# A change to a kernel

A Trainium2 kernel in Tile. Each change is traced through the code before it is run; then its result is given, and at the end why.

## The inputs

From the reference program:

~~~python
D_MODEL = 1024
BATCH = 1
SEQ = 512
DEPTH = 1
HEAD_DIM = 64
MOBA_HEADS = 8
NSA_HEADS = 8
NSA_GROUPS = 2
NSA_HPG = NSA_HEADS // NSA_GROUPS
N_HEADS_TOTAL = MOBA_HEADS + NSA_HEADS
MOBA_WIDTH = MOBA_HEADS * HEAD_DIM
NSA_WIDTH = NSA_HEADS * HEAD_DIM
NSA_KV_WIDTH = NSA_GROUPS * HEAD_DIM
MOBA_BLOCK = 256
MOBA_TOPK = 3
CMP_LEN = 32
CMP_STRIDE = 16
CMP_HIDDEN = 256
SEL_BLOCK = 64
SEL_TOPN = 16
WINDOW = 512
NUM_BUCKETS = 32
MAX_DISTANCE = 1024
Q_CHUNK = 64
EPS = 1e-6
NEG = -1e30
BIG = 1e30
SPLIT_SIZES = (MOBA_WIDTH, MOBA_WIDTH, MOBA_WIDTH, MOBA_WIDTH, NSA_WIDTH, NSA_KV_WIDTH, NSA_KV_WIDTH, NSA_KV_WIDTH, NSA_KV_WIDTH, NSA_KV_WIDTH, NSA_KV_WIDTH, 3 * NSA_HEADS, NSA_WIDTH, 2 * D_MODEL)
IN_WIDTH = sum(SPLIT_SIZES)
kernel_name = 'hybrid_moba_nsa_gated_block'
_drawn_inputs = setup_inputs
def setup_inputs(seed: int = 0) -> dict:
    key = jax.random.key(seed)
    ks = jax.random.split(key, 19)
    def normal(k, shape, s):
        return jax.random.normal(k, shape, jnp.float32) * s
    def gain(k, shape):
        return 1.0 + 0.1 * jax.random.normal(k, shape, jnp.float32)
    L = DEPTH
    flat = CMP_LEN * HEAD_DIM
    return {
        'x': normal(ks[0], (BATCH, SEQ, D_MODEL), 1.0),
        'norm_w': gain(ks[1], (L, D_MODEL)),
        'w_in': normal(ks[2], (L, D_MODEL, IN_WIDTH), D_MODEL ** -0.5),
        'q_norm_a': gain(ks[3], (L, HEAD_DIM)),
        'k_norm_a': gain(ks[4], (L, HEAD_DIM)),
        'q_norm_b': gain(ks[5], (L, HEAD_DIM)),
        'k_norm_cmp': gain(ks[6], (L, HEAD_DIM)),
        'k_norm_sel': gain(ks[7], (L, HEAD_DIM)),
        'k_norm_win': gain(ks[8], (L, HEAD_DIM)),
        'cmp_pos_k': normal(ks[9], (L, CMP_LEN, HEAD_DIM), 0.1),
        'cmp_w1_k': normal(ks[10], (L, flat, CMP_HIDDEN), flat ** -0.5),
        'cmp_w2_k': normal(ks[11], (L, CMP_HIDDEN, HEAD_DIM), CMP_HIDDEN ** -0.5),
        'cmp_pos_v': normal(ks[12], (L, CMP_LEN, HEAD_DIM), 0.1),
        'cmp_w1_v': normal(ks[13], (L, flat, CMP_HIDDEN), flat ** -0.5),
        'cmp_w2_v': normal(ks[14], (L, CMP_HIDDEN, HEAD_DIM), CMP_HIDDEN ** -0.5),
        'rel_bias': normal(ks[15], (NUM_BUCKETS, N_HEADS_TOTAL), 0.5),
        'w_branch_a': normal(ks[16], (L, MOBA_WIDTH, D_MODEL), MOBA_WIDTH ** -0.5),
        'w_branch_b': normal(ks[17], (L, NSA_WIDTH, D_MODEL), NSA_WIDTH ** -0.5),
        'w_out': normal(ks[18], (L, D_MODEL, D_MODEL), D_MODEL ** -0.5),
    }
def setup_inputs(seed=0):
    import zlib
    import numpy as np
    out = dict(_drawn_inputs(seed))
    spreads = {}
    factors = {'norm_w': 3.103,
     'q_norm_a': 8.0,
     'k_norm_a': 8.0,
     'q_norm_b': 8.0,
     'k_norm_cmp': 8.0,
     'k_norm_sel': 8.0,
     'k_norm_win': 8.0,
     'cmp_pos_k': 8.0,
     'cmp_pos_v': 7.002}
    for name, (base, spread) in spreads.items():
        noise = np.random.default_rng([zlib.crc32(name.encode()), seed]).standard_normal(out[name].shape)
        drawn = base * np.exp(spread * noise) if base else spread * noise
        out[name] = jnp.asarray(drawn.astype(out[name].dtype))
    for name, factor in factors.items():
        out[name] = (out[name] * factor).astype(out[name].dtype)
    return out
~~~

## The kernel

This version passes the check below.

~~~python
from contextlib import ExitStack
import numpy as np
import concourse.bass as bass
import concourse.tile as tile
from concourse import mybir
from concourse._compat import with_exitstack
F32 = mybir.dt.float32
F32R = mybir.dt.float32r
AF = mybir.ActivationFunctionType
ALU = mybir.AluOpType
AX = mybir.AxisListType
S = 512
D = 1024
DH = 64
P = 128
NT = S // P
KT = D // P
NEG = -1e30
EPS = 1e-6
TW = 640
C32 = 32
CMPH = 256
COFF, NCST = {}, 0
for _n, _w in (("ident", P), ("ii", DH), ("cmask", NT * C32), ("rowv", NT), ("hmask", 4), ("pos", 32), ("w2", 256)):
    COFF[_n] = (NCST, _w)
    NCST += _w
POFF = [0, 128, 384, 768]
WT = 560
NATT = 26
NST = 11
NRAW = 6
RATIO = 1.1
QA, KA_, VA, ZA, QB, KC, VC, KSL, VSL, KWN, VWN, GB, ZB, GM = (
    0, 512, 1024, 1536, 2048, 2560, 2688, 2816, 2944, 3072, 3200, 3328, 3352, 3864)
def tok_pieces():
    r = lambda a, n: list(range(a, a + n))
    d = {f"qk{p}": r(QA + 128 * p, 128) + r(KA_ + 128 * p, 128) for p in range(4)}
    d.update({f"v{i}": r(VA + 256 * i, 256) for i in range(2)})
    d.update({f"qb{i}": r(QB + 256 * i, 256) for i in range(2)})
    d["kb"] = r(KSL, 128) + r(KWN, 128) + r(GB, 24)
    d["vb"] = r(VSL, 128) + r(VWN, 128)
    return d
def chan_pieces():
    out = {"kc": KC, "vc": VC}
    for j in range(4):
        out[f"za{j}"] = ZA + 128 * j
        out[f"zb{j}"] = ZB + 128 * j
    for j in range(16):
        out[f"gm{j}"] = GM + 128 * j
    return out
def tok_layout():
    lay, n = {}, 0
    for name, cols in tok_pieces().items():
        lay[name] = (n, KT // 2, len(cols))
        n += KT // 2
    return lay, n
@with_exitstack
def hybrid_kernel(ctx: ExitStack, tc: tile.TileContext, x, norm_w, wtok, wchan, gains, w1,
                  relone, wbr, wout, consts, out):
    nc = tc.nc
    cp = ctx.enter_context(tc.tile_pool(name="cp", bufs=1))
    wp = ctx.enter_context(tc.tile_pool(name="wp", bufs=6))
    pg = ctx.enter_context(tc.tile_pool(name="pg", bufs=2, space=bass.MemoryType.PSUM))
    pss = ctx.enter_context(tc.tile_pool(name="pss", bufs=2, space=bass.MemoryType.PSUM))
    pst = ctx.enter_context(tc.tile_pool(name="pst", bufs=2, space=bass.MemoryType.PSUM))
    pso = ctx.enter_context(tc.tile_pool(name="pso", bufs=1, space=bass.MemoryType.PSUM))
    psm = ctx.enter_context(tc.tile_pool(name="psm", bufs=1, space=bass.MemoryType.PSUM))
    drp = ctx.enter_context(tc.tile_pool(name="drp", bufs=1, space=bass.MemoryType.DRAM))
    ctx.enter_context(tc.manual_schedule(engines={mybir.EngineType.PE}))
    uid = [0]
    def nm(s):
        uid[0] += 1
        return f"{s}{uid[0]}"
    hi_engine = [0]
    def load_w(src, n, engines="PAP"):
        raw = wp.tile([P, WT], F32, name=nm("wr"), tag="wraw", bufs=NRAW)
        nc.sync.dma_start(out=raw[:, :n], in_=src)
        hi = wp.tile([P, WT], F32R, name=nm("wh"), tag="whi")
        lo = wp.tile([P, WT], F32R, name=nm("wl"), tag="wlo")
        e = engines[hi_engine[0] % len(engines)]
        hi_engine[0] += 1
        if e == "P":
            nc.gpsimd.tensor_scalar(hi[:, :n], raw[:, :n], 1.0, 1.0, op0=ALU.mult, op1=ALU.mult)
        elif e == "A":
            nc.scalar.copy(hi[:, :n], raw[:, :n])
        else:
            nc.vector.tensor_copy(hi[:, :n], raw[:, :n])
        nc.vector.tensor_sub(lo[:, :n], raw[:, :n], hi[:, :n].bitcast(F32))
        return hi, lo
    def load_ws(srcs, n, w, engines="PAP"):
        r = []
        for src in srcs:
            hi, lo = load_w(src, n, engines)
            r += [(hi[:, k:k + w], lo[:, k:k + w]) for k in range(0, n, w)]
        return r
    def mm3(dst, sts, mvs):
        n = len(sts)
        cost = dst.shape[-1] * 0.4217 * 3
        for k in range(n):
            (sh, sl), (mh, ml) = sts[k], mvs[k]
            nc.tensor.matmul(dst, sh, mh, start=(k == 0), stop=False)
            nc.tensor.matmul(dst, sh, ml, start=False, stop=False)
            nc.tensor.matmul(dst, sl, mh, start=False, stop=(k == n - 1))
            yield cost
    hh = cp.tile([P, KT, S], F32R, name="hh")
    hl = cp.tile([P, KT, S], F32R, name="hl")
    mhalf = cp.tile([P, 8], F32, name="mhalf")
    nc.gpsimd.memset(mhalf, -0.5)
    cst = cp.tile([P, NCST], F32, name="cst")
    gn = cp.tile([P, 6, DH], F32, name="gn")
    rel = cp.tile([32, 16], F32, name="rel")
    identr = cp.tile([P, P], F32R, name="identr")
    def cview(name):
        o, n = COFF[name]
        return cst[:, o:o + n]
    ident = cview("ident")
    ii = cview("ii")
    cmask = cview("cmask").rearrange("p (b c) -> p b c", b=NT)
    rowv = cview("rowv")
    hmask = cview("hmask")
    pos = cview("pos").rearrange("p (k i) -> p k i", k=2)
    w2t = cview("w2").rearrange("p (k a d) -> p k a d", k=2, a=2)
    def rsqrt_mean(dst, ss, n, w, parts=P):
        nc.vector.tensor_scalar(ss, ss, 1.0 / n, EPS, op0=ALU.mult, op1=ALU.add)
        nc.gpsimd.tensor_tensor(dst, ss, mhalf[:parts, :w], op=ALU.pow)
    ap_ = ctx.enter_context(tc.tile_pool(name="att", bufs=NATT))
    sp = ctx.enter_context(tc.tile_pool(name="sp", bufs=2))
    def att(name, dt=F32R):
        return ap_.tile([P, 512], dt, name=nm(name), tag="a")
    xts = [[att("x", F32) for _ in range(2)] for _ in range(NT)]
    def load_x(t):
        for i in range(2):
            nc.sync.dma_start(out=xts[t][i], in_=x[t * P:(t + 1) * P, i * 512:(i + 1) * 512])
    load_x(0)
    nc.sync.dma_start(out=ident, in_=consts[:, :P])
    nw = sp.tile([P, D], F32, name="nw", tag="P")
    nc.sync.dma_start(out=nw, in_=bass.AP(tensor=norm_w.tensor, offset=norm_w.offset, ap=[[0, P], [1, D]]))
    load_x(1)
    nc.vector.tensor_copy(identr, ident)
    def x_norm(t):
        ss = sp.tile([P, 2], F32, name=nm("xss"), tag="xss", bufs=4)
        for i in range(2):
            sq = sp.tile([P, 512], F32, name=nm("xsq"), tag="sb", bufs=3)
            nc.scalar.activation(sq, xts[t][i], AF.Square, accum_out=ss[:, i:i + 1])
        rr = sp.tile([P, 1], F32, name=nm("xr"), tag="xr", bufs=4)
        nc.vector.tensor_add(ss[:, 0:1], ss[:, 0:1], ss[:, 1:2])
        rsqrt_mean(rr, ss[:, 0:1], D, 1)
        for i in range(2):
            nc.vector.scalar_tensor_tensor(xts[t][i], xts[t][i], rr, nw[:, i * 512:(i + 1) * 512],
                                           op0=ALU.mult, op1=ALU.mult)
    def x_turn(t):
        for g in range(2):
            pt = (pst if g else pss).tile([P, 4, P], F32, name=nm("pxt"), tag="t" if g else "s")
            for k in range(4):
                nc.tensor.transpose(pt[:, k, :], xts[t][g][:, k * P:(k + 1) * P], ident)
            hs = hh[:, 4 * g:4 * g + 4, t * P:(t + 1) * P]
            nc.scalar.copy(hs, pt)
            nc.vector.tensor_sub(hl[:, 4 * g:4 * g + 4, t * P:(t + 1) * P], pt, hs.bitcast(F32))
    padz = []
    for i in range(1):
        a = cp.tile([P, 2, 2 * P], F32R, name=f"padz{i}")
        nc.vector.tensor_scalar_mul(a[:, :, 0:P], ident.unsqueeze(1).to_broadcast([P, 2, P]), 0.0)
        padz.append(a)
    kcs = cp.tile([P, 2, 256], F32R, name="kcs")
    for i in range(2):
        nc.vector.tensor_scalar_mul(kcs[:, i, 64:192], ident, 0.0)
        nc.vector.tensor_scalar_mul(kcs[:, i, 192:256], ident[:, :64], 0.0)
    gate = cp.tile([P, 24, NT], F32, name="gate")
    tlay, _ = tok_layout()
    cnames = list(chan_pieces())
    def gemm_tok(name, emit, before=None):
        i0, nt, n = tlay[name]
        ws = load_ws([wtok[i0 + i][:, :2 * n] for i in range(nt)], 2 * n, n)
        for t in range(NT):
            if before:
                before(t)
            ps = pg.tile([P, 512], F32, name=nm("pgt"), tag="g")
            yield from mm3(ps[:, :n], [(hh[:, k, t * P:(t + 1) * P], hl[:, k, t * P:(t + 1) * P])
                                       for k in range(KT)], ws)
            emit(t, ps)
    def gemm_chan(name, emit):
        c = cnames.index(name)
        ws = load_ws([wchan[c, i] for i in range(2)], 512, P)
        ps = pg.tile([P, 512], F32, name=nm("pgc"), tag="g")
        yield from mm3(ps, ws, [(hh[:, k, :], hl[:, k, :]) for k in range(KT)])
        emit(ps)
    def norm_split(dst, ps, g0, g1=None):
        raw = sp.tile([P, 4, DH], F32, name=nm("nraw"), tag="nraw", bufs=4)
        nc.scalar.copy(raw, ps.rearrange("p (h d) -> p h d", h=4))
        xn = sp.tile([P, 4, DH], F32, name=nm("nxn"), tag="nxn", bufs=4)
        nc.scalar.activation(xn, raw, AF.Square)
        ss = sp.tile([P, 4], F32, name=nm("nss"), tag="nss", bufs=4)
        nc.vector.reduce_sum(ss, xn, axis=AX.X)
        r = sp.tile([P, 4], F32, name=nm("nr"), tag="nr", bufs=4)
        rsqrt_mean(r, ss, DH, 4)
        nc.vector.tensor_mul(xn, raw, r.unsqueeze(2).to_broadcast([P, 4, DH]))
        if g1 is None:
            nc.gpsimd.tensor_mul(xn, xn, gn[:, g0, :].unsqueeze(1).to_broadcast([P, 4, DH]))
        else:
            for i, g in enumerate((g0, g1)):
                nc.gpsimd.tensor_mul(xn[:, 2 * i:2 * i + 2, :], xn[:, 2 * i:2 * i + 2, :],
                                     gn[:, g, :].unsqueeze(1).to_broadcast([P, 2, DH]))
        split(dst, xn)
    def split(dst, src):
        nc.scalar.copy(dst[:, :, 0, :], src)
        nc.vector.tensor_sub(dst[:, :, 1, :], src, dst[:, :, 0, :].bitcast(F32))
    def hl4(t):
        return t.rearrange("p (h s d) -> p h s d", s=2, d=DH)
    toks = {}
    def proj_norm(name, g0, g1=None, before=None):
        toks[name] = [None] * NT
        def emit(t, ps):
            toks[name][t] = att(name)
            norm_split(hl4(toks[name][t]), ps[:, :256], g0, g1)
            if name == "kb":
                e = sp.tile([P, 24], F32, name=nm("ge"), tag="ge")
                nc.scalar.activation(e, ps[:, 256:280], AF.Exp, scale=-1.0)
                nc.vector.tensor_scalar_add(e, e, 1.0)
                nc.vector.reciprocal(gate[:, :, t], e)
        yield from gemm_tok(name, emit, before)
        done.add(name)
    def proj_v(name):
        toks[name] = [None] * NT
        def emit(t, ps):
            toks[name][t] = att(name)
            split(hl4(toks[name][t]), ps[:, :256].rearrange("p (h d) -> p h d", d=DH))
        yield from gemm_tok(name, emit)
        done.add(name)
    rtab = drp.tile([16, TW], F32, name="rtab")
    btab = [drp.tile([4, P, S], F32, name=f"btab{i}") for i in range(4)]
    def bias_rows():
        oh = sp.tile([32, S], F32, name="oh", tag="gmt", bufs=3)
        nc.sync.dma_start(out=oh, in_=relone[:, 16:])
        ps = psm.tile([P, 512], F32, name="pR", tag="m")
        nc.tensor.matmul(ps[:16, :], rel, oh, start=True, stop=True)
        rt = sp.tile([16, TW], F32, name="rt", tag="P")
        nc.gpsimd.memset(rt[:, S:], NEG)
        nc.vector.tensor_copy(rt[:, :S], ps[:16, :])
        nc.sync.dma_start(out=rtab, in_=rt)
        yield 870
    def skew_bias(i):
        base = rtab[4 * i:4 * i + 1, :]
        nc.sync.dma_start(out=btab[i], in_=bass.AP(tensor=base.tensor, offset=base.offset + P - 1,
                                                   ap=[[TW, 4], [-1, P], [1, S]]))
    def load_bias(h):
        T = sp.tile([P, S], F32, name=nm("T"), tag="T")
        nc.sync.dma_start(out=T, in_=btab[h // 4][h % 4])
        return T
    def compress_w(kv):
        box = []
        yield from gemm_chan("kc" if kv == 0 else "vc", box.append)
        ps = box[0]
        X = sp.tile([P, 2, 256], F32, name=nm("X"), tag="sb", bufs=3)
        for g in range(2):
            for l in range(2):
                src = ps[g * 64:(g + 1) * 64, :].rearrange("p (j l) -> p l j", l=2)[:, l, :]
                if l == 0:
                    nc.scalar.copy(X[0:64, g, :], src)
                else:
                    nc.vector.tensor_copy(X[64:128, g, :], src)
        XW = sp.tile([P, 16, 2, C32], F32, name=nm("XW"), tag="P")
        nc.gpsimd.memset(XW[:, :, :, 31:32], 0.0)
        for g in range(2):
            v = X[:, g, :].rearrange("p (c i) -> p i c", i=8)
            for i8 in range(2):
                eng = nc.vector if i8 else nc.gpsimd
                eng.tensor_tensor(XW[:, 8 * i8:8 * i8 + 8, g, 0:31], v[:, :, i8:i8 + 31],
                                  pos[:, kv, 8 * i8:8 * i8 + 8].unsqueeze(2).to_broadcast([P, 8, 31]), op=ALU.add)
        st = []
        for q in range(4):
            xs = att("xs")
            split(xs.rearrange("p (i s c) -> p i s c", s=2, c=64),
                  XW[:, 4 * q:4 * q + 4].rearrange("p i g c -> p i (g c)"))
            st += [xs[:, i * P:(i + 1) * P] for i in range(4)]
        return st
    def compress_h(kv, st):
        hps = pg.tile([P, 512], F32, name=nm("hps"), tag="g")
        for q in range(8):
            ws = load_ws([w1[kv, q]], 512, 256)
            for i in range(2):
                c = 2 * q + i
                nc.tensor.matmul(hps[:, :256], st[c], ws[i][0], start=(c == 0), stop=False)
                nc.tensor.matmul(hps[:, :256], st[c], ws[i][1], start=False, stop=(c == 15))
                yield 216
        hs = sp.tile([P, CMPH], F32, name=nm("hs"), tag="c1")
        nc.scalar.copy(hs, hps[:, :256])
        return hs
    def compress_g(hs):
        u = psm.tile([P, 512], F32, name=nm("pu"), tag="m")
        for a in range(2):
            nc.tensor.matmul(u[:, a * 64:(a + 1) * 64], hs[:, a * P:(a + 1) * P], ii, start=True, stop=True)
        u = u[:, :P]
        t1 = sp.tile([P, P], F32, name=nm("gt"), tag="c2")
        nc.scalar.activation(t1, u, AF.Square)
        nc.vector.tensor_scalar(t1, t1, 0.044715, 1.0, op0=ALU.mult, op1=ALU.add)
        nc.vector.tensor_mul(t1, t1, u)
        nc.scalar.activation(t1, t1, AF.Tanh, scale=0.7978845608028654)
        nc.vector.scalar_tensor_tensor(t1, t1, 1.0, u, op0=ALU.add, op1=ALU.mult)
        return t1
    def compress_k2(G):
        ps = psm.tile([P, 512], F32, name="pk2", tag="m")
        for a in range(2):
            nc.tensor.matmul(ps[:64, :64], G[:, a * 64:(a + 1) * 64], w2t[:, 0, a, :], start=(a == 0), stop=(a == 1))
        kr = sp.tile([64, DH], F32, name="kr", tag="c4", bufs=1)
        nc.vector.tensor_scalar_mul(kr, ps[:64, :64], 0.5)
        sq = sp.tile([64, DH], F32, name="ksq", tag="c5", bufs=1)
        ss = sp.tile([64, 1], F32, name="kss", tag="nss", bufs=4)
        nc.scalar.activation(sq, kr, AF.Square, accum_out=ss)
        r = sp.tile([64, 1], F32, name="kr1", tag="nr", bufs=4)
        rsqrt_mean(r, ss, DH, 1, 64)
        nc.vector.scalar_tensor_tensor(kr, kr, r, gn[:64, 3, :], op0=ALU.mult, op1=ALU.mult)
        kh = sp.tile([64, 2, DH], F32R, name="kh", tag="c6", bufs=1)
        nc.scalar.copy(kh[:, 0, :], kr)
        nc.vector.tensor_sub(kh[:, 1, :], kr, kh[:, 0, :].bitcast(F32))
        return kh
    def compress_k3(kh):
        pt = psm.tile([P, 512], F32R, name="pkt", tag="m")
        nc.tensor.transpose(pt[:, :64], kh.rearrange("p s d -> p (s d)"), identr[:64, :64])
        nc.scalar.copy(kcs[:, 0, :64], pt[:, :64].bitcast(F32))
        nc.vector.tensor_copy(kcs[0:64, 1, :64], pt[64:128, :64].bitcast(F32))
        nc.scalar.copy(kcs[64:128, 1, :64], pt[0:64, :64].bitcast(F32))
        done.add("cmpk")
    vz = []
    def compress_v2(t1):
        G = sp.tile([P, 4, 4, C32], F32, name="Gv", tag="sb", bufs=3)
        nc.vector.tensor_copy(G, t1.rearrange("p (q c) -> p q c", c=C32).unsqueeze(2).to_broadcast([P, 4, 4, C32]))
        ps = psm.tile([P, 512], F32, name="pv2", tag="m")
        for g in range(2):
            for a in range(2):
                nc.tensor.matmul(ps[:, g * 64:(g + 1) * 64], G[:, 2 * a + g].rearrange("p r c -> p (r c)"),
                                 w2t[:, 1, a, :], start=(a == 0), stop=(a == 1))
        vr = sp.tile([P, 2, DH], F32, name="vr", tag="c8", bufs=1)
        nc.vector.tensor_scalar_mul(vr, ps[:, :P].rearrange("p (g d) -> p g d", g=2), 0.5)
        vh = sp.tile([P, 2, 2, DH], F32R, name="vh", tag="c9", bufs=1)
        split(vh, vr)
        for g in range(2):
            vz.append(att("vz"))
            for i in range(4):
                nc.vector.tensor_scalar_mul(vz[g][:, i * P:(i + 1) * P],
                                            vh[:, g].rearrange("p s d -> p (s d)").bitcast(F32), hmask[:, i:i + 1])
        done.add("cmpv")
    def stack(srcs, pool, tag):
        pt = pool.tile([P, 512], F32R, name=nm("pq"), tag=tag)
        for t in range(NT):
            nc.tensor.transpose(pt[:, t * P:(t + 1) * P], srcs[t], identr)
        return pt
    def heads(name, i):
        return [toks[name][t][:, i * P:(i + 1) * P] for t in range(NT)]
    def q_stack(srcs):
        pt = stack(srcs, psm, "m")
        qs = sp.tile([P, S], F32R, name=nm("qs"), tag="st", bufs=NST)
        nc.scalar.copy(qs, pt.bitcast(F32))
        return qs
    def k_stack(srcs):
        pt = stack(srcs, pst, "t")
        ks = sp.tile([P, S], F32R, name=nm("ks"), tag="st", bufs=NST)
        kx = sp.tile([P, S], F32R, name=nm("kx"), tag="st", bufs=NST)
        nc.scalar.copy(ks, pt.bitcast(F32))
        nc.vector.tensor_copy(kx[0:64, :], pt[64:128, :].bitcast(F32))
        nc.scalar.copy(kx[64:128, :], pt[0:64, :].bitcast(F32))
        return ks, kx
    npz = [0]
    class Unit:
        def __init__(u, q, ks, v, T, gate, first, last, before=None, after=None):
            u.q, u.ks, u.v, u.T, u.gate = q, ks, v, T, gate
            u.first, u.last, u.before, u.after = first, last, before, after
        def start(u):
            u.pb = sp.tile([P, 1280], F32, name=nm("P"), tag="P")
            u.st = sp.tile([P, 3, NT], F32, name=nm("sst"), tag="sst", bufs=3)
        def qk(u, b):
            qs, (ks, kx), st = u.q(), u.ks(), u.st
            L = P * (b + 1)
            n = max(L, 256)
            sps = pss.tile([P, 512], F32, name=nm("sps"), tag="s")
            nc.tensor.matmul(sps[:, :n], qs[:, b * P:(b + 1) * P], ks[:, :n], start=True, stop=False)
            nc.tensor.matmul(sps[:, :n], qs[:, b * P:(b + 1) * P], kx[:, :n], start=False, stop=True)
            sb = sp.tile([P, S], F32, name=nm("sb"), tag="sb", bufs=3)
            nc.vector.tensor_tensor_reduce(sb[:, :L], sps[:, :L], u.T()[:, S - L:], scale=-1.0, scalar=3e38,
                                           op0=ALU.add, op1=ALU.min, accum_out=st[:, 0, b:b + 1])
            pv = u.pb[:, POFF[b]:POFF[b] + L]
            nc.scalar.activation(pv, sb[:, :L], AF.Exp, bias=st[:, 0, b:b + 1], scale=-1.0,
                                 accum_out=st[:, 1, b:b + 1])
            nc.vector.reciprocal(st[:, 2, b:b + 1], st[:, 1, b:b + 1])
            g = 1.0 if u.gate is None else u.gate[:, b:b + 1]
            nc.gpsimd.tensor_scalar(pv, pv, st[:, 2, b:b + 1], g, op0=ALU.mult, op1=ALU.mult)
            return n * 0.4217 * 2
        def tr(u, kb):
            pt = pst.tile([P, 512], F32, name=nm("pt"), tag="t")
            for b in range(kb, NT):
                nc.tensor.transpose(pt[:, (b - kb) * P:(b - kb + 1) * P],
                                    u.pb[:, POFF[b] + kb * P:POFF[b] + (kb + 1) * P], ident)
            w = S - kb * P
            if kb < 3:
                ph = wh = sp.tile([P, S], F32R, name=nm("ph"), tag="ph", bufs=3)[:, :w]
                pl = wl = sp.tile([P, S], F32R, name=nm("pl"), tag="pl", bufs=3)[:, :w]
            else:
                z = padz[0]
                npz[0] += 1
                ph, pl, wh, wl = z[:, 0, P:], z[:, 1, P:], z[:, 0, :], z[:, 1, :]
            nc.scalar.copy(ph, pt[:, :w])
            nc.vector.tensor_sub(pl, pt[:, :w], ph.bitcast(F32))
            u.p = getattr(u, "p", {})
            u.p[kb] = wh, wl
            return (4 - kb) * 109
        def pv(u, kb):
            if kb == 0:
                if u.first:
                    O[0] = pso.tile([P, 512], F32, name=nm("O"), tag="o")
            wh, wl = u.p[kb]
            n = wh.shape[-1]
            st = u.first and kb == 0
            nc.tensor.matmul(O[0][:, S - n:], u.v()[kb], wh, start=st, stop=False)
            nc.tensor.matmul(O[0][:, S - n:], u.v()[kb], wl, start=False,
                             stop=(u.last and kb == 3 and not u.before))
            c = n * 0.4217 * 2
            if kb == 3 and u.last:
                if u.before:
                    u.before(O[0])
                    c += 432
                u.after(O[0])
            return c
    O = [None]
    done = set()
    ys = {}
    zs = {}
    yhl = {}
    def o_out(O, m, h):
        c = (m, h // 2)
        row = 64 * (h % 2)
        if row == 0:
            ys[c] = att("ys", F32)
        tmp = sp.tile([DH, S], F32, name=nm("ot"), tag="gmt", bufs=3)
        nc.scalar.copy(tmp, O[64:128, :])
        nc.vector.tensor_add(ys[c][row:row + 64, :], O[0:64, :], tmp)
        if row:
            done.add(("y",) + c)
            y_try(c)
    def y_try(c):
        if ("y",) + c in done and c in zs:
            nc.gpsimd.tensor_mul(ys[c], ys[c], zs[c])
    def moba_units():
        us = []
        for h in range(8):
            p, i = h // 2, h % 2
            box = {}
            def pre(h=h, p=p, i=i, box=box):
                yield ("need", f"qk{p}")
                yield ("need", f"v{h // 4}")
                box["q"] = q_stack(heads(f"qk{p}", i))
                yield 224
                box["k"] = k_stack(heads(f"qk{p}", 2 + i))
                box["T"] = load_bias(h)
                yield 224
            u = Unit(lambda box=box: box["q"], lambda box=box: box["k"], lambda h=h: heads(f"v{h // 4}", h % 4),
                     lambda box=box: box["T"], None, True, True, None, lambda o, h=h: o_out(o, "a", h))
            us.append((pre, u))
        return us
    def nsa_units(g):
        us = []
        box = {"q": []}
        def pre0():
            for n in ("kb", "vb", f"qb{g}", "cmpk", "cmpv"):
                yield ("need", n)
            sc = sp.tile([P, 4, NT, C32], F32, name=nm("sc"), tag="sb", bufs=3)
            box["sc"] = sc
            box["k"] = []
            for br in range(2):
                box["k"].append(k_stack(heads("kb", 2 * br + g)))
                yield 224
            for i in range(4):
                q = q_stack(heads(f"qb{g}", i))
                box["q"].append(q)
                yield 224
            for i in range(4):
                q = box["q"][i]
                for b2 in range(2):
                    sps = pss.tile([P, 2, 256], F32, name=nm("scp"), tag="s")
                    for b in range(2):
                        bs = slice((2 * b2 + b) * P, (2 * b2 + b + 1) * P)
                        nc.tensor.matmul(sps[:, b, :], q[:, bs], kcs[:, 0], start=True, stop=False)
                        nc.tensor.matmul(sps[:, b, :], q[:, bs], kcs[:, 1], start=False, stop=True)
                    nc.vector.tensor_add(sc[:, i, 2 * b2:2 * b2 + 2, :], sps[:, :, g * C32:(g + 1) * C32],
                                         cmask[:, 2 * b2:2 * b2 + 2, :])
                    yield 440
            m = sp.tile([P, 16], F32, name=nm("cm"), tag="cm")
            s3 = sc.rearrange("p i b c -> p (i b) c")
            bc = lambda z: z.unsqueeze(2).to_broadcast([P, 16, C32])
            nc.vector.reduce_max(m, s3, axis=AX.X)
            nc.vector.tensor_sub(s3, s3, bc(m))
            nc.scalar.activation(s3, s3, AF.Exp)
            den = sp.tile([P, 16], F32, name=nm("cd"), tag="cd")
            nc.vector.reduce_sum(den, s3, axis=AX.X)
            nc.vector.reciprocal(den, den)
            d4 = den.rearrange("p (i b) -> p i b", b=NT)
            nc.vector.tensor_mul(d4, d4, rowv.unsqueeze(1).to_broadcast([P, 4, NT]))
            gc = gate[:, 12 * g:12 * g + 12, :].rearrange("p (i k) b -> p i k b", k=3)
            nc.vector.tensor_mul(d4, d4, gc[:, :, 0, :])
            pcs = sp.tile([P, NT, 4, C32], F32, name=nm("pc"), tag="gmt", bufs=3)
            nc.gpsimd.tensor_mul(pcs.rearrange("p b i c -> p i b c"), sc, d4.unsqueeze(3).to_broadcast([P, 4, NT, C32]))
            box["pcs"] = pcs
            box["T", 0] = load_bias(8 + 4 * g)
        def pre1():
            pt = pst.tile([P, 512], F32, name=nm("pct"), tag="t")
            for b in range(NT):
                nc.tensor.transpose(pt[:, b * P:(b + 1) * P], box["pcs"][:, b].rearrange("p i c -> p (i c)"), ident)
            ch = att("ch")
            cl = att("cl")
            nc.scalar.copy(ch, pt)
            nc.vector.tensor_sub(cl, pt, ch.bitcast(F32))
            box["c"] = (ch, cl)
            yield 436
        for i in range(4):
            h = 4 * g + i
            for br in range(2):
                def before(o, i=i):
                    nc.tensor.matmul(o, vz[g][:, i * P:(i + 1) * P], box["c"][0], start=False, stop=False)
                    nc.tensor.matmul(o, vz[g][:, i * P:(i + 1) * P], box["c"][1], start=False, stop=True)
                def pre(i=i, h=h, br=br):
                    if i == 0 and br == 0:
                        yield from pre0()
                    elif br == 0:
                        box["T", i] = load_bias(8 + h)
                    if i == 1 and br == 0:
                        yield from pre1()
                u = Unit(lambda i=i: box["q"][i], lambda br=br: box["k"][br], lambda br=br: heads("vb", 2 * br + g),
                         lambda i=i: box["T", i], gate[:, 3 * h + 1 + br, :], br == 0, br == 1,
                         before if br == 1 else None, lambda o, h=h: o_out(o, "b", h))
                us.append((pre, u))
        return us
    def attention():
        units = nsa_units(0) + nsa_units(1) + moba_units()
        pres = [p() for p, _ in units]
        yield from pres[0]
        yield from pres[1]
        prev = None
        for n in range(len(units) + 1):
            u = units[n][1] if n < len(units) else None
            nxt = pres[n + 2] if n + 2 < len(units) else iter(())
            if u:
                u.start()
            for s in range(NT):
                if u:
                    yield u.qk(NT - 1 - s)
                if prev:
                    yield prev.tr(s)
                    if s > 1:
                        yield prev.pv(s - 2)
                v = next(nxt, None)
                if v is not None:
                    yield v
            if prev:
                yield prev.pv(2)
                yield prev.pv(3)
            yield from nxt
            prev = u
    def zgate(m, j):
        box = []
        yield from gemm_chan(f"z{m}{j}", box.append)
        th = sp.tile([P, S], F32, name=nm("th"), tag="gmt", bufs=3)
        nc.scalar.activation(th, box[0], AF.Tanh, scale=0.5)
        zs[m, j] = att("zs", F32)
        nc.vector.scalar_tensor_tensor(zs[m, j], th, 1.0, box[0], op0=ALU.add, op1=ALU.mult)
        y_try((m, j))
    gms = {}
    def gmgate(w, j):
        box = []
        yield from gemm_chan(f"gm{8 * w + j}", box.append)
        gms[w, j] = sp.tile([P, S], F32, name=nm("gm"), tag="gmt", bufs=3)
        nc.scalar.activation(gms[w, j], box[0], AF.Tanh, scale=0.5)
    def mix(g1, g2, ratio):
        t1 = t2 = 0.0
        live = True
        for v in g1:
            yield v
            t1 += v
            while live and t2 * ratio < t1:
                w = next(g2, None)
                if w is None:
                    live = False
                else:
                    yield w
                    t2 += w
        yield from g2
    def gemms():
        x_norm(0)
        x_norm(1)
        def turns(t):
            if t == 0:
                for u in (2, 3):
                    load_x(u)
                    x_norm(u)
                nc.sync.dma_start(out=gn, in_=bass.AP(tensor=gains.tensor, offset=gains.offset,
                                                      ap=[[0, P], [1, 6 * DH]]))
                nc.sync.dma_start(out=cst[:, P:], in_=consts[:, P:])
                nc.sync.dma_start(out=rel, in_=relone[:, :16])
                nc.vector.tensor_scalar_mul(gn[:, 0, :], gn[:, 0, :], 0.125)
                nc.vector.tensor_scalar_mul(gn[:, 2, :], gn[:, 2, :], 0.125)
            for u in ((0, 1), (2,), (3,), ())[t]:
                x_turn(u)
        yield from proj_norm("qb0", 2, before=turns)
        st0 = yield from compress_w(0)
        st1 = yield from compress_w(1)
        yield from bias_rows()
        def cmp():
            hs = yield from compress_h(0, st0)
            hs1 = yield from compress_h(1, st1)
            yield 1000
            G = compress_g(hs)
            yield 1000
            kh = compress_k2(G)
            yield 1500
            compress_k3(kh)
            G = compress_g(hs1)
            yield 1500
            compress_v2(G)
        def kv():
            yield from proj_norm("kb", 4, 5)
            yield from proj_v("vb")
        yield from mix(kv(), cmp(), 1.9)
        skew_bias(2)
        yield "go"
        yield from proj_norm("qb1", 2)
        skew_bias(3)
        for j in range(4):
            yield from zgate("b", j)
        for j in range(2):
            yield from zgate("a", j)
        skew_bias(0)
        yield from proj_norm("qk0", 0, 1)
        yield from proj_v("v0")
        yield from proj_norm("qk1", 0, 1)
        yield from zgate("a", 2)
        skew_bias(1)
        yield from proj_norm("qk2", 0, 1)
        yield from proj_v("v1")
        yield from proj_norm("qk3", 0, 1)
        yield from zgate("a", 3)
        yield "end"
    A, F = attention(), gemms()
    fdone = [False]
    def fstep():
        v = next(F, "end") if not fdone[0] else "end"
        if v == "end":
            fdone[0] = True
        return v
    while fstep() != "go":
        pass
    ta = tf = 0.0
    for v in A:
        if isinstance(v, tuple):
            while v[1] not in done:
                c = fstep()
                assert c != "end", v
                if not isinstance(c, str):
                    tf += c
            ta = max(ta, tf / RATIO)
            continue
        ta += v
        while tf < ta * RATIO and not fdone[0]:
            c = fstep()
            if not isinstance(c, str):
                tf += c
    while not fdone[0]:
        fstep()
    for c in [(m, j) for m in "ab" for j in range(4)]:
        hi, lo = att("yh"), att("yl")
        nc.scalar.copy(hi, ys[c])
        nc.vector.tensor_sub(lo, ys[c], hi.bitcast(F32))
        yhl[c] = hi, lo
    def run(g):
        for _ in g:
            pass
    mh, ml = [], []
    for j in range(8):
        run(gmgate(0, j))
        run(gmgate(1, j))
        gm = [gms[0, j], gms[1, j]]
        ws = load_ws([wbr[j, i] for i in range(2)], 512, P)
        for w in range(2):
            ps = pg.tile([P, 512], F32, name=nm("pbr"), tag="g")
            run(mm3(ps, ws[4 * w:4 * w + 4], [yhl["ab"[w], k] for k in range(4)]))
            nc.vector.scalar_tensor_tensor(gm[w], gm[w], 1.0, ps, op0=ALU.add, op1=ALU.mult)
        nc.gpsimd.tensor_add(gm[0], gm[0], gm[1])
        a = sp.tile([P, S], F32R, name=nm("mh"), tag="st", bufs=NST)
        if j < 3:
            b = sp.tile([P, S], F32R, name=nm("ml"), tag="st", bufs=NST)
        else:
            b = sp.tile([P, S], F32R, name=nm("ml"), tag=("ph", "pl")[j % 2], bufs=3)
        nc.scalar.copy(a, gm[0])
        nc.vector.tensor_sub(b, gm[0], a.bitcast(F32))
        mh.append(a)
        ml.append(b)
    xr = {}
    for half in range(2):
        for t in range(NT):
            xr[t, half] = att("xr", F32)
            nc.sync.dma_start(out=xr[t, half], in_=x[t * P:(t + 1) * P, half * 512:(half + 1) * 512])
    for c in range(4):
        ws = load_ws([wout[c, i] for i in range(4)], 512, 256)
        for t in range(NT):
            ps = pg.tile([P, 512], F32, name=nm("po"), tag="g")
            run(mm3(ps[:, :256], [(mh[k][:, t * P:(t + 1) * P], ml[k][:, t * P:(t + 1) * P]) for k in range(KT)], ws))
            xv = xr[t, c // 2][:, (c % 2) * 256:(c % 2 + 1) * 256]
            nc.vector.scalar_tensor_tensor(xv, ps[:, :256], 0.25, xv, op0=ALU.mult, op1=ALU.add)
            nc.sync.dma_start(out=out[t * P:(t + 1) * P, c * 256:(c + 1) * 256], in_=xv)
def _consts():
    i = np.arange(S)
    edges = np.array([16, 21, 27, 35, 46, 59, 77, 99, 128, 166, 216, 280, 363, 470])
    dist = S - 1 - i
    bucket = np.where(dist < 16, dist, 16 + (dist[:, None] >= edges[None, 1:]).sum(1))
    onehot = (np.arange(32)[:, None] == bucket[None, :]).astype(np.float32)
    ident = np.eye(P, dtype=np.float32)
    ii = np.concatenate([np.eye(64, dtype=np.float32)] * 2, 0)
    t = np.arange(NT)[None, :] * P + np.arange(P)[:, None]
    c = np.arange(C32)
    cmask = np.where(16 * c[None, None, :] + 31 <= t[:, :, None], 0.0, NEG).astype(np.float32)
    rowv = (t >= 31).astype(np.float32)
    hmask = (np.arange(P)[:, None] // C32 == np.arange(4)[None, :]).astype(np.float32)
    return onehot, dict(ident=ident, ii=ii, cmask=cmask.reshape(P, -1), rowv=rowv, hmask=hmask)
def _layout(inp):
    f = {k: np.asarray(v) for k, v in inp.items()}
    w_in = f["w_in"][0]
    lay, n = tok_layout()
    wtok = np.zeros((n, P, WT), np.float32)
    for name, cols in tok_pieces().items():
        i0, nt, m = lay[name]
        wtok[i0:i0 + nt, :, :2 * m] = w_in[:, cols].reshape(nt, 2, P, m).transpose(0, 2, 1, 3).reshape(nt, P, 2 * m)
    ch = lambda w: w.reshape(-1, 4, P, P).transpose(0, 2, 1, 3).reshape(-1, P, 4 * P)
    wchan = np.stack([ch(w_in[:, c:c + P]) for c in chan_pieces().values()])
    gains = np.concatenate([f[k][0] for k in ("q_norm_a", "k_norm_a", "q_norm_b", "k_norm_cmp",
                                               "k_norm_sel", "k_norm_win")])
    posT = np.stack([f[k][0].reshape(16, 2, DH).transpose(1, 2, 0).reshape(P, 16)
                     for k in ("cmp_pos_k", "cmp_pos_v")], 1)
    w1 = np.stack([f[k][0].reshape(8, 2, P, CMPH).transpose(0, 2, 1, 3).reshape(8, P, 512)
                   for k in ("cmp_w1_k", "cmp_w1_v")])
    w2 = np.stack([f[k][0].reshape(2, P, DH).transpose(1, 0, 2) for k in ("cmp_w2_k", "cmp_w2_v")], 1)
    wbr = np.stack([np.concatenate([ch(f[k][0][:, j * P:(j + 1) * P]) for k in ("w_branch_a", "w_branch_b")], 0)
                    for j in range(8)])
    wo = f["w_out"][0].reshape(4, 2, P, 4, 256).transpose(3, 0, 2, 1, 4).reshape(4, 4, P, 512)
    onehot, cd = _consts()
    cd.update(pos=posT.reshape(P, -1), w2=w2.reshape(P, -1))
    d = dict(x=f["x"][0], norm_w=f["norm_w"][0], wtok=wtok, wchan=wchan, gains=gains, w1=w1,
             relone=np.concatenate([f["rel_bias"], onehot], 1), wbr=wbr, wout=wo,
             consts=np.concatenate([cd[k] for k in COFF], 1))
    return {k: np.ascontiguousarray(v) for k, v in d.items()}
_ORDER = ["x", "norm_w", "wtok", "wchan", "gains", "w1", "relone", "wbr", "wout", "consts"]
def kernel(**inputs):
    import concourse.bacc as bacc
    from concourse.bass_utils import run_bass_kernel_spmd
    lay = _layout(inputs)
    nc = bacc.Bacc("TRN2", target_bir_lowering=False, num_devices=1)
    arrays, args = {}, []
    for name in _ORDER:
        a = lay[name]
        arrays[f"in_{name}"] = a
        args.append(nc.dram_tensor(f"in_{name}", a.shape, mybir.dt.from_np(a.dtype), kind="ExternalInput").ap())
    args.append(nc.dram_tensor("out_y", (S, D), F32, kind="ExternalOutput").ap())
    with tile.TileContext(nc, schedule_with_timeline_sim=True) as tc:
        hybrid_kernel(tc, *args)
    r = run_bass_kernel_spmd(nc, [arrays], core_ids=[0])
    return r.results[0]["out_y"].reshape(1, S, D)
~~~

## The check

Each version is built for the chip and then run in the instruction-level simulator with its race detector on. The run must end, and the outputs must be finite and agree with the reference within bounds. A version can fail by a data race, a semaphore race, a deadlock, NaN or inf, wrong values, a read of memory that it has not written, or a refusal by the build. The simulator fills memory that was never written with NaN and refuses most reads of bytes that still belong to an earlier tile. Tile gives a tile its slot at its first write; tiles of one tag take their slots in the order in which the code first writes them, while other ready work may be reordered; a deadlock over slots is found when the kernel is built.

## Change 1, to the kernel above

~~~diff
--- before.py
+++ after.py
@@ -26,10 +26,11 @@
     NCST += _w
 POFF = [0, 128, 384, 768]
 WT = 560
-NATT = 26
-NST = 11
+NATT = 37
 NRAW = 6
-RATIO = 1.1
+RATIO_A = 2.4
+RATIO_B = 1.0
+MIX = 3.5
 QA, KA_, VA, ZA, QB, KC, VC, KSL, VSL, KWN, VWN, GB, ZB, GM = (
     0, 512, 1024, 1536, 2048, 2560, 2688, 2816, 2944, 3072, 3200, 3328, 3352, 3864)
 def tok_pieces():
@@ -348,13 +349,13 @@
         return [toks[name][t][:, i * P:(i + 1) * P] for t in range(NT)]
     def q_stack(srcs):
         pt = stack(srcs, psm, "m")
-        qs = sp.tile([P, S], F32R, name=nm("qs"), tag="st", bufs=NST)
+        qs = att("qs")
         nc.scalar.copy(qs, pt.bitcast(F32))
         return qs
     def k_stack(srcs):
         pt = stack(srcs, pst, "t")
-        ks = sp.tile([P, S], F32R, name=nm("ks"), tag="st", bufs=NST)
-        kx = sp.tile([P, S], F32R, name=nm("kx"), tag="st", bufs=NST)
+        ks = att("ks")
+        kx = att("kx")
         nc.scalar.copy(ks, pt.bitcast(F32))
         nc.vector.tensor_copy(kx[0:64, :], pt[64:128, :].bitcast(F32))
         nc.scalar.copy(kx[64:128, :], pt[0:64, :].bitcast(F32))
@@ -528,7 +529,7 @@
                 us.append((pre, u))
         return us
     def attention():
-        units = nsa_units(0) + nsa_units(1) + moba_units()
+        units = moba_units() + nsa_units(0) + nsa_units(1)
         pres = [p() for p, _ in units]
         yield from pres[0]
         yield from pres[1]
@@ -597,10 +598,15 @@
                 nc.vector.tensor_scalar_mul(gn[:, 2, :], gn[:, 2, :], 0.125)
             for u in ((0, 1), (2,), (3,), ())[t]:
                 x_turn(u)
-        yield from proj_norm("qb0", 2, before=turns)
+        yield from proj_norm("qk0", 0, 1, before=turns)
+        yield from bias_rows()
+        skew_bias(0)
+        yield from proj_v("v0")
+        yield "go"
+        yield from proj_norm("qk1", 0, 1)
+        skew_bias(1)
         st0 = yield from compress_w(0)
         st1 = yield from compress_w(1)
-        yield from bias_rows()
         def cmp():
             hs = yield from compress_h(0, st0)
             hs1 = yield from compress_h(1, st1)
@@ -613,28 +619,23 @@
             G = compress_g(hs1)
             yield 1500
             compress_v2(G)
-        def kv():
+        def rest():
+            yield from proj_norm("qk2", 0, 1)
+            yield from proj_v("v1")
+            yield from proj_norm("qk3", 0, 1)
+            skew_bias(2)
+            yield from proj_norm("qb0", 2)
             yield from proj_norm("kb", 4, 5)
             yield from proj_v("vb")
-        yield from mix(kv(), cmp(), 1.9)
-        skew_bias(2)
-        yield "go"
+        yield from mix(rest(), cmp(), MIX)
+        skew_bias(3)
+        for j in range(2):
+            yield from zgate("a", j)
         yield from proj_norm("qb1", 2)
-        skew_bias(3)
+        for j in range(2, 4):
+            yield from zgate("a", j)
         for j in range(4):
             yield from zgate("b", j)
-        for j in range(2):
-            yield from zgate("a", j)
-        skew_bias(0)
-        yield from proj_norm("qk0", 0, 1)
-        yield from proj_v("v0")
-        yield from proj_norm("qk1", 0, 1)
-        yield from zgate("a", 2)
-        skew_bias(1)
-        yield from proj_norm("qk2", 0, 1)
-        yield from proj_v("v1")
-        yield from proj_norm("qk3", 0, 1)
-        yield from zgate("a", 3)
         yield "end"
     A, F = attention(), gemms()
     fdone = [False]
@@ -646,17 +647,20 @@
     while fstep() != "go":
         pass
     ta = tf = 0.0
+    ratio = RATIO_A
     for v in A:
         if isinstance(v, tuple):
+            if v[1] == "kb":
+                ratio = RATIO_B
             while v[1] not in done:
                 c = fstep()
                 assert c != "end", v
                 if not isinstance(c, str):
                     tf += c
-            ta = max(ta, tf / RATIO)
+            ta = tf = 0.0
             continue
         ta += v
-        while tf < ta * RATIO and not fdone[0]:
+        while tf < ta * ratio and not fdone[0]:
             c = fstep()
             if not isinstance(c, str):
                 tf += c
@@ -681,11 +685,8 @@
             run(mm3(ps, ws[4 * w:4 * w + 4], [yhl["ab"[w], k] for k in range(4)]))
             nc.vector.scalar_tensor_tensor(gm[w], gm[w], 1.0, ps, op0=ALU.add, op1=ALU.mult)
         nc.gpsimd.tensor_add(gm[0], gm[0], gm[1])
-        a = sp.tile([P, S], F32R, name=nm("mh"), tag="st", bufs=NST)
-        if j < 3:
-            b = sp.tile([P, S], F32R, name=nm("ml"), tag="st", bufs=NST)
-        else:
-            b = sp.tile([P, S], F32R, name=nm("ml"), tag=("ph", "pl")[j % 2], bufs=3)
+        a = att("mh")
+        b = att("ml")
         nc.scalar.copy(a, gm[0])
         nc.vector.tensor_sub(b, gm[0], a.bitcast(F32))
         mh.append(a)
~~~

### Trace

1. The diff, hunk by hunk.
   - Constants: `NATT` goes 26 to 37, `NST` goes away, `RATIO` becomes `RATIO_A`, `RATIO_B`, and `MIX` is new.
   - `q_stack`/`k_stack`: `qs`, `ks`, `kx` move from tag "st" (11 slots of 2 KiB) to tag "a".
   - `attention`: MoBA units run first, then the two NSA groups.
   - `gemms`: new projection order, `bias_rows` and the `skew_bias` calls move, "go" comes after `v0`.
   - Driver: ratio switch at "kb", `ta = tf = 0.0` after each need.
   - Tail: `mh`, `ml` become `att` tiles.

2. Space. Tag "a" gains 11 slots of 2048 bytes and tag "st" loses 11 of 2048. The sum is unchanged. The tail's `ml` no longer uses "ph"/"pl", which keep their 3 slots each through `tr`. Nothing grows.

3. Leftover names. `NST` appeared in `q_stack`, `k_stack` and the tail; all are replaced. `RATIO` was used in two driver lines; both are replaced. `att("mh")` gives F32R [P,512], as before. Operands keep shape and dtype.

4. Data loaded before use. `gn`, `cst[:, P:]` and `rel` are loaded in `turns(0)`, now called by `qk0`'s `before`. `emit(0)` follows, so `norm_split(..., 0, 1)` reads a loaded `gn`, with gain 0 scaled by 0.125. `bias_rows` reads `rel` after that. `rtab` is written before `skew_bias(0)`.

5. Does each `load_bias(h)` come after its `skew_bias(h//4)` in program order? Head 0 reads `btab[0]`: skewed before "go". Head 4 reads `btab[1]` and needs `qk2`, which is inside `mix`, after `skew_bias(1)`. Head 8 reads `btab[2]` and needs `kb`, `vb`, `qb0`; `rest()` calls `skew_bias(2)` before `qb0`. Head 12 needs `qb1`, which follows `skew_bias(3)`. Closed.

6. Does each need precede "end"? `cmpk` and `cmpv` are added in `compress_k3` and `compress_v2`, inside `mix`. `mix` runs `yield from g2` to its end. All names are produced, so the assert does not fire.

7. PSUM "m" has one buffer and `pg` two. `compress_h` holds `hps` in "g" over 8 trips while `rest()` takes "g" tiles. In `mix`, a "g" tile for `rest` rotates over 2 slots: `hps` in slot 0, then `rest` tiles in the other. Is a slot handed out by rotation or from the free pool? The Tile pages say slots come from a free pool, and the former `mix(kv(), cmp(), 1.9)` had the same concurrency with two tiles open. One slot remains for `rest`; its matmuls to that slot wait only for the previous `emit`, whose ops do not depend on `hps`. Attention takes "s", "t", "o", "m", never "g". Closed.

8. `psm` "m" now: `q_stack` in attention interleaves with `bias_rows`, `compress_g`, `compress_k2`, `compress_k3`, `compress_v2`. Each allocates, matmuls and evacuates without a yield between allocation and last PE use. `q_stack` copies out before its following yield. `compress_g` reads `u` through `scalar_tensor_tensor` before returning. Closed.

9. Tag "P", two slots: `nw`, `rt`, `XW`, and unit `pb`. The former order placed `XW` and `rt` before "go"; now `compress_w` runs after "go", beside units holding `pb`. Unit n holds `pb` until `tr(3)` in iteration n+1, where the first write in `qk(3)` of unit n+1 takes the second slot. `XW`'s first write needs a slot. Say `XW` is made while units n and n-1 both hold `pb`: it waits for n-1's last transpose, later on PE. `XW` is read by `split` to `xs`, and PE consumes `xs` only in `compress_h`. A PE stall ahead of unit n-1's transposes would need a PE instruction dependent on `XW` emitted before them.

10. PE is in manual schedule, so its order is code order. `st0` first meets PE in `compress_h`, after `compress_w(1)`'s GEMM, which takes 8 yields of 512 columns, 648 each, and `XW` 0 then `XW` 1. With ratio 2.4, one attention yield near 216 to 432 pulls about 500 to 1000 of `tf`: one or two matmul groups. So about 5000 of `tf` lies between the two `XW`s, about 2100 of `ta`. A unit costs qk 1295 + tr 1090 + pv about 1080, about 3400 of `ta`. Needs change this: unit n's pre for `qk1` runs F without advancing A.

11. The pulls by need. Before the loop, `pres[0]` and `pres[1]` need `qk0`, `v0`: done at "go". Unit 2's pre (needs `qk1`) is run inside iteration n=0 at s=0, after `u.qk(3)` of unit 0. There F runs through `qk1` to done; `compress_w(0)` is not reached. Iteration 0 and 1 then proceed. Unit 4's pre (needs `qk2`) is run in iteration n=2, s=0: after unit 2 `start`, `qk(3)` of unit 2, `prev.tr(0)` of unit 1. F then runs until `qk2` is done. Between, `ta` from iterations 0 and 1 (about 1300 plus 3400) times 2.4 gives about 11000 of `tf`, and `compress_w(0)` plus `compress_w(1)` costs 16 yields of 648, about 10400. So both are probably reached around the end of iteration 1, or else during the need in iteration 2.

12. If `compress_w(1)` is pulled by the need in iteration 2, PE order there is: `tr(0)` of unit 1, then `compress_h`'s matmuls on `st0` inside `mix`, then `qk2` done, then `tr(1)`, then, in the need for `v1`, the first matmuls on `st1`, then `tr(2..3)` of unit 1. At that point `pb` of units 1 and 2 are both first written (unit 2's `qk(3)` wrote its P) and both have later readers. An `XW` made after unit 2's `pb` would wait for unit 1's `tr(3)`, which PE reaches only after `compress_h`: a cycle. An `XW` made before unit 2's `pb` waits for unit 0's transposes, which lie earlier, and is safe.

13. Where exactly, then? Sum more carefully. After the need of `qk1`, `ta = tf = 0`. Iteration 0 remainder: two stack yields 224+224 and qk(2) 324 (n=384), qk(1) 216, qk(0) 216: about 1204; pre interleaves all. Iteration 1: qk 432+324+216+216 = 1188; tr 436+327+218+109 = 1090; pv 432+324+216+216 = 1188 (pv(3) uses n=256); unit 3's pre 448. Its needs `qk1` and `v0` are already done, but each tuple still resets `ta = tf = 0.0`, losing only the small overshoot. Total `ta` near 1204+3914 = 5118; iteration 2 before the need adds 432+436 = 868. At 2.4 the pull before iteration 2 starts is about 12300 plus overshoots, against 10360 for both `compress_w`s. `qk(3)` of unit 2 is itself traced after that. So both `XW`s are created before unit 2's `pb`, at about 5180/2.4 = 2160 and 10360/2.4 = 4320 of `ta`.

14. `XW` 0 at `ta` 2160: 1204 in iteration 0, so about 950 into iteration 1, after `pb` of unit 1 is held and unit 0 is in `tr`. It waits for unit 0's `tr(3)`. `XW` 1 at 4320 lies about 3100 into iteration 1, near `pv`, after unit 0's `tr(3)`. It waits for `XW` 0 or unit 1's `pb`. `XW` 0 is freed by its splits, with no PE dependence. `compress_h` begins after 10360, about the last 800 of iteration 1, after unit 0's `tr(3)`. No cycle there; the next `pb`, of unit 2, waits for `XW` 1's splits. Closed, with margin of about 1900 of `tf`.

15. Tag "a" occupancy, 37 slots. `xts` 8 free early. MoBA: each `qk` 4, `v` 4, `xs` 8, stacks 3 per unit. Late in MoBA, counted as if all were live at once: `qk2`, `v1`, `qk3` 12, `qb0`, `kb`, `vb` 12, `ys` up to 4, stacks about 9, `vz` 2: near 37 to 39 with `xs` gone, an upper bound. Can an early `qb0`/`kb` tile block F on PE ahead of attention transposes? F's GEMM runs ahead only by ratio; at need `qk3` (iteration 4) `ys` 2, `v0` freed only after unit 3's `pv`. A high count there, with `qk2` and `xs` as if still live: `v0` 4, `qk2` 4, `v1` 4, `qk3` 4, stacks 9, `xs` 4 to 8, `ys` 2: about 31 to 35. The NSA phase: `qb0`, `kb`, `vb` 12, `ys` 4 plus `zs` 4, stacks 8, `vz` 2, `ch`/`cl` 2, `qb1` 4: about 36, and zb `zs` 4 with `ys` b. `zs` a are freed as `y_try` multiplies. Tight but dependent on timing. The tail: `ys` 8, `yh`/`yl` 16, then `mh`/`ml` 16, `xr` 8. 16+16 = 32, plus `xr` after `yhl` dies: fits.

16. Forecast: the riskiest access is tag "a" sharing by `qs`, `ks`, `kx` with the projections, where a blocked first write would be a slot deadlock at build; no printed line shows it over 37 for certain. The deliberate 37 equals 26+11 and the reset driver looks tuned. A pass is more likely, with deadlock the alternative.

Verdict before the run: it passes the check (chance of passing: 62 in 100).

### Result

The version deadlocked.

~~~text
DeadlockException: Deadlock detected!
Tile T225_1100 (needed by I-1101, InstDMACopy from kernel.py::248) is waiting for a slot of tag 'T' of pool 'sp' (bufs=2); all of that tag's slots are held by T113_640, T159_866.
Tile XW168_898 (needed by I-899, InstMemset from kernel.py::263) is waiting for a slot of tag 'P' of pool 'sp' (bufs=2); all of that tag's slots are held by P114_648, P160_871.
Tile wh239_1155 (needed by I-1157, InstTensorCopy from kernel.py::86) is waiting for a slot of tag 'whi' of pool 'wp' (bufs=6); all of that tag's slots are held by wh198_1012, wh201_1018, wh204_1024, wh207_1030, wh214_1048, wh220_1084.
Tile wr276_1331 (needed by I-1332, InstDMACopy from kernel.py::78) is waiting for a slot of tag 'wraw' of pool 'wp' (bufs=6); all of that tag's slots are held by wr238_1153, wr244_1187, wr253_1225, wr256_1250, wr265_1291, wr273_1325.
If the tiles on a line above must be live at the same time, raise bufs= for their tag or give some of them another tag.
  line 759, in kernel: with tile.TileContext(nc, schedule_with_timeline_sim=True) as tc:
~~~

## Trying a fix

`XW168_898` waits for a slot of tag 'P'. `P114_648` is the `pb` of unit 0 and `P160_871` that of unit 1; unit 0's is released only after its `tr(3)`. Step 14 puts `compress_h` after that transpose. Each reset `ta = tf = 0.0` drops the overshoot of `tf`, so the first matmul of `compress_h` is emitted in iteration 1 at s=2, after `q_stack`, before `qk(0)` and `tr(3)`. PE keeps code order: that matmul needs `st0`, thus `XW168_898`, thus the later `tr(3)`. The lines for 'T' and 'whi' follow from the stalled PE; 'wraw' backs up behind 'whi'. The change moved `compress_w` past "go". One repair is to keep `XW` from waiting on a `pb`. An own tag costs 4096 bytes and only about 1 KiB is left, so both calls go before "go".

~~~diff
--- before.py
+++ after.py
@@ -603,9 +603,9 @@
         skew_bias(0)
         yield from proj_v("v0")
+        st0 = yield from compress_w(0)
+        st1 = yield from compress_w(1)
         yield "go"
         yield from proj_norm("qk1", 0, 1)
         skew_bias(1)
-        st0 = yield from compress_w(0)
-        st1 = yield from compress_w(1)
         def cmp():
             hs = yield from compress_h(0, st0)
~~~

Before "go" tag "P" serves only `nw`, `rt` and the two `XW` tiles, none of which waits for an attention transpose; afterwards only `pb` tiles use it. `pos` is loaded in `turns`. No space is added. The eight `xs` tiles live earlier, giving about 31 of 37 slots in iteration 1 and, by count, at most about 35 later. The main risk is a second slot wait in tag "a" or "gmt" that the first deadlock hid; the counts make it unlikely. Chance of passing: 85 in 100.

The patched version passed the check.

The run confirms that no deadlock over slots is left when the kernel is built, so the feared second one in tag "a" or "gmt" did not show; the patched version was not run on a chip. The patch cures the fault. It gives up the overlap of both `compress_w` GEMMs with attention, which now starts after them. `XW` in two 2048-byte halves of tag "gmt" might keep that overlap; this is untested.

## Why change 1 failed

The rule comes from `manual_schedule` for PE together with first-write order within a tag: a tile may wait for a slot only if, for at least one tile holding a slot of that tag, no PE instruction that depends on the waiting tile stands ahead of the PE instructions that the holder's release needs. Before the change both `compress_w` calls ran ahead of "go", when no `pb` existed, so `XW` could not wait for attention.

On a chip. The build stops while the instructions are being ordered, so no program exists and nothing reaches a chip.

The trace in hindsight. Step 12 described this cycle one unit later, but its last sentence, that an `XW` made before unit 2's `pb` "is safe", is false of the first `XW`: unit 0's `tr(3)` does not lie earlier on PE than `compress_h`.

Step 13 said each reset loses "only the small overshoot". In fact `ta = tf = 0.0` discards about 518, 340 and 381, and the need for `qk1` has already emitted one 648 group of `compress_w(0)` uncounted, where step 11 said that `compress_w(0)` "is not reached". Together that is about 1887. At `q_stack` in s=2 of iteration 1, 3812 of `ta` times 2.4 is about 9149; adding 1887 passes the 10364 of sixteen groups plus one 324 group.

Step 14's "margin of about 1900" is the distance from 10360 to the 12300 at the end of iteration 1, which is the wrong distance: work pulled early lengthens it and moves `compress_h` ahead of `tr(3)`. Its "after unit 0's `tr(3)`" is false both for `XW` 1 and for `compress_h`, and its place for `XW` 0, "about 950 into iteration 1", should be about 868. `XW` 1 is made after `pv(0)` in s=2, at about 3588 of `ta`, not at the 4320 of steps 13 and 14, and not "around the end of iteration 1" as step 11 guessed.

Step 10's 1295 for qk and "about 1080" for pv are both 1188. Step 8 listed `bias_rows` among the work that interleaves with attention, but it now runs before "go"; its conclusion stands.

Step 15's fear over tag "a" is not a fault of this run: the patched version keeps its 37 slots, holds the eight `xs` tiles from an earlier point, and passes.

To carry over. When a change to a generator-interleaved kernel moves a tile in among long-lived users of the same tag that can fill its slots, step the driver yield by yield, including counter resets and overshoot. Then check whether an in-order PE instruction depending on that tile precedes, for every slot holder, a PE instruction that the holder's release needs.
